# A change to a kernel

A Trainium2 kernel in Tile. Each change is traced through the code before it is run; then its result is given, and at the end why.

## The inputs

From the reference program:

~~~python
D_MODEL = 2048
BATCH = 1
SEQ = 512
DEPTH = 1
CHUNK = 64
N_META = 16
Q_BLOCK = 128
EPS = 1e-6
NEG_BIG = -1e30
MLA_HEADS = 8
Q_LORA = 512
KV_LORA = 512
NOPE_DIM = 128
ROPE_DIM = 64
V_DIM = 128
ROPE_THETA = 10000.0
SB_HEADS = 8
SB_HEAD_DIM = 128
A_WIDTH = MLA_HEADS * V_DIM
B_WIDTH = SB_HEADS * SB_HEAD_DIM
IN_SPLITS = (Q_LORA, KV_LORA, ROPE_DIM, B_WIDTH, B_WIDTH, B_WIDTH, D_MODEL, D_MODEL)
IN_COLS = sum(IN_SPLITS)
PEER_HEADS = 8
PEER_NKEYS = 128
PEER_N_EXPERTS = PEER_NKEYS * PEER_NKEYS
PEER_TOPK = 16
PEER_QDIM = 256
PEER_HALF = PEER_QDIM // 2
PEER_BLOCK = 128
kernel_name = "hybrid_mla_stickbreaking_peer_block"
_drawn_inputs = setup_inputs
def setup_inputs(seed: int = 0) -> dict:
    key = jax.random.key(seed)
    ks = jax.random.split(key, 20)
    f32 = jnp.float32
    def nrm(k, shape, scale):
        return jax.random.normal(k, shape, f32) * scale
    def gain(k, shape):
        return 1.0 + 0.05 * jax.random.normal(k, shape, f32)
    offsets = jax.random.randint(ks[1], (BATCH, 1), 0, 64) * CHUNK
    positions = (offsets + jnp.arange(SEQ, dtype=jnp.int32)[None, :]).astype(jnp.int32)
    return {
        "x": nrm(ks[0], (BATCH, SEQ, D_MODEL), 1.0),
        "positions": positions,
        "meta_tokens": nrm(ks[2], (N_META, D_MODEL), 1.0),
        "norm_mix_g": gain(ks[3], (DEPTH, D_MODEL)),
        "w_in": nrm(ks[4], (DEPTH, D_MODEL, IN_COLS), D_MODEL ** -0.5),
        "mla_q_norm_g": gain(ks[5], (DEPTH, Q_LORA)),
        "mla_w_uq": nrm(ks[6], (DEPTH, Q_LORA, MLA_HEADS * (NOPE_DIM + ROPE_DIM)), Q_LORA ** -0.5),
        "mla_kv_norm_g": gain(ks[7], (DEPTH, KV_LORA)),
        "mla_w_uk": nrm(ks[8], (DEPTH, KV_LORA, MLA_HEADS * NOPE_DIM), KV_LORA ** -0.5),
        "mla_w_uv": nrm(ks[9], (DEPTH, KV_LORA, MLA_HEADS * V_DIM), KV_LORA ** -0.5),
        "w_branch_a": nrm(ks[10], (DEPTH, A_WIDTH, D_MODEL), A_WIDTH ** -0.5),
        "w_branch_b": nrm(ks[11], (DEPTH, B_WIDTH, D_MODEL), B_WIDTH ** -0.5),
        "w_out": nrm(ks[12], (DEPTH, D_MODEL, D_MODEL), D_MODEL ** -0.5),
        "norm_ffn_g": gain(ks[13], (DEPTH, D_MODEL)),
        "peer_w_q": nrm(ks[14], (DEPTH, D_MODEL, PEER_HEADS * PEER_QDIM), D_MODEL ** -0.5),
        "peer_sub_keys": nrm(ks[15], (DEPTH, PEER_HEADS, 2, PEER_NKEYS, PEER_HALF), PEER_HALF ** -0.5),
        "peer_u": nrm(ks[16], (DEPTH, PEER_N_EXPERTS, D_MODEL), D_MODEL ** -0.5),
        "peer_v": nrm(ks[17], (DEPTH, PEER_N_EXPERTS, D_MODEL), 0.2),
        "final_norm_g": gain(ks[18], (D_MODEL,)),
    }
def setup_inputs(seed=0):
    import zlib
    import numpy as np
    out = dict(_drawn_inputs(seed))
    spreads = {}
    factors = {'mla_q_norm_g': 8.0, 'mla_kv_norm_g': 7.213, 'norm_ffn_g': 8.0}
    for name, (base, spread) in spreads.items():
        noise = np.random.default_rng([zlib.crc32(name.encode()), seed]).standard_normal(out[name].shape)
        drawn = base * np.exp(spread * noise) if base else spread * noise
        out[name] = __import__('jax').numpy.asarray(drawn.astype(out[name].dtype))
    for name, factor in factors.items():
        out[name] = (out[name] * factor).astype(out[name].dtype)
    return out
~~~

## The kernel

This version passes the check below. Parts that the changes do not touch are left out, as marked.

~~~python
import math
from contextlib import ExitStack
from itertools import islice
import numpy as np
import concourse.bass as bass
import concourse.tile as tile
from concourse import mybir
F32 = mybir.dt.float32
F32R = mybir.dt.float32r
BF16 = mybir.dt.bfloat16
F16 = mybir.dt.float16
I32 = mybir.dt.int32
U32 = mybir.dt.uint32
AF = mybir.ActivationFunctionType
ALU = mybir.AluOpType
AX = mybir.AxisListType
PSUM = bass.MemoryType.PSUM
DRAM = bass.MemoryType.DRAM
NOSYNC = mybir.DependencyInfo(mybir.DependencyClass.NoSync, mybir.DependencyReason.DATA)
SYNC = mybir.DependencyInfo(mybir.DependencyClass.Sync, mybir.DependencyReason.DATA)
P = 128
D = 2048
KC = D // P
SEQ = 512
META = 16
LEN = SEQ + META
XW = 576
EPS = 1e-6
NEG = -1e30
H = 8
QL = 512
ROPE = 64
NK = 128
NE = NK * NK
TOPK = 16
TA = SEQ - P
NS = 128, 32, 16, 8
NB = sum(NS[1:])
ND = TA - NB
BO = [sum(NS[i + 1:]) for i in range(len(NS))]
BC = [slice(ND + BO[i], ND + BO[i] + n) for i, n in enumerate(NS)]
NT = 3
GRP = 4
TB, TH = 32, 16
NBT = -(-ND // TH)
GW = 32768.0
QM, QS = 3, 5
NG = NK // GRP
STAY = (6, 7)
STEPS = [[(g, q) for q in ((0, 1, 2) if i % 2 == 0 else (3, 4, 5)) for g in (i - 1, i) if 0 <= g < NG] +
         [(i, q) for q in STAY if i < NG] for i in range(NG + 1)]
BLOCKS = [b for step in STEPS for b in step]
assert len(set(BLOCKS)) == len(BLOCKS) == 8 * NG
IN_SPLITS = (512, 512, 64, 1024, 1024, 1024, D, D)
OFFS = np.cumsum((0,) + IN_SPLITS)
CONST = {}
MIXER_CONST = ("perm", "freq", "sign", "halfpi")
EARLY_CONST = ("tri", "neg")
# ... lines 59 to 75 left out
    for part in range(3):
# ... lines 77 to 85 left out
CONST_ARR = _constants()
MLA_MASK = np.zeros((4, LEN + SEQ), np.float32)
# ... lines 88 to 90 left out
SELECT = np.concatenate([np.arange(P)[:, None] * n // P == np.arange(n)[None, :] for n in NS[1:]], axis=1).astype(np.float32)
GAINS = {"mix": (0, 16), "q": (16, 20), "kv": (20, 24), "ffn": (24, 40), "fin": (40, 56)}
FRONT = []
# ... lines 94 to 114 left out
FIDX = {n: i for i, n in enumerate(FRONT)}
# ... lines 116 to 122 left out
    def blk(w):
        n = w.shape[0] // P
        return np.ascontiguousarray(w.reshape(n, P, P).transpose(1, 0, 2)).reshape(P, n * P)
    def half(w, hf):
        return blk(w[hf * 1024:(hf + 1) * 1024])
# ... lines 128 to 175 left out
def _two_pi_pieces(scale):
    out, rest = [], 2.0 * math.pi * scale
    for _ in range(4):
        e = math.frexp(rest)[1]
        q = math.ldexp(math.floor(math.ldexp(rest, 11 - e)), e - 11)
        out.append(q)
        rest -= q
    return out
class Tail:
    def __init__(self, t, first):
        self.t, self.first = t, first
    def __getitem__(self, key):
        k, n = self.first + key[1].start // P, (key[1].stop - key[1].start) // P
        return self.t[:, k, SEQ - P:] if n == 1 else self.t[:, k:k + n, SEQ - P:]
def body(tc, nc, a, dbg=None):
    V, S, T, G, SP = nc.vector, nc.scalar, nc.tensor, nc.gpsimd, nc.sync
    top = ExitStack()
    cp = top.enter_context(tc.tile_pool(name="const", bufs=1, side="left"))
    wp = top.enter_context(tc.tile_pool(name="weights", bufs=3, side="left"))
    pp = top.enter_context(tc.tile_pool(name="psum", bufs=8, space=PSUM))
    dp = top.enter_context(tc.tile_pool(name="dram", bufs=1, space=DRAM))
    def ps_tile(name="ps"):
        return pp.tile([P, 512], F32, name=name, tag="ps")
    more = {"n": 0, "pool": None, "tails": None}
    def raw_half():
        return wp.tile([P, 1024], F32, name="wr", tag="wr", bufs=4)
    def wtile(src, eng=None, parts=False):
# ... lines 203 to 206 left out
        else:
            w_ = more["pool"] if more["pool"] is not None and more["n"] % 4 == 0 else wp
            hi = w_.tile([P, 1024], F32R, name="wh", tag="wh")
            lo = w_.tile([P, 1024], F32R, name="wl", tag="wl")
        def load(s):
            SP.dma_start(raw[:, s], src[:, s])
            r = raw[:, s].rearrange("p (k c) -> p k c", c=P) if isinstance(hi, Tail) else raw[:, s]
            more["last"] = S.activation(hi[:, s], r, AF.Copy)
            sub = (eng or V).tensor_sub(lo[:, s], r, hi[:, s].bitcast(F32))
            if eng is not G:
                more["lo"] = sub
# ... lines 218 to 221 left out
    def front(name, m=0, hf=0, eng=None, parts=False):
        return wtile(a["front"][FIDX[(name, m, hf)]], eng, parts)
    def mm3(ps, wh, wl, xh, xl, start, stop):
        T.matmul(ps, wl, xh, start=start, stop=False)
        T.matmul(ps, wh, xl, start=False, stop=False)
        T.matmul(ps, wh, xh, start=False, stop=stop)
    def split(hi, lo, src, eng=None):
        S.activation(hi, src, AF.Copy)
        return (eng or V).tensor_sub(lo, src, hi.bitcast(F32))
    def dump(name, ap):
        if dbg is not None and name in dbg:
            SP.dma_start(dbg[name], ap)
    def ln_exp(after=None):
        ins = S.preload_act_table_set("natural_log_exp_and_others")
        if after is not None:
            tc.add_manual_dep(ins.ins, after.ins.name, NOSYNC, reason="after the last function of another set")
    ln_exp()
    gn = cp.tile([P, 56], F32, name="gn")
    SP.dma_start(gn, a["gains"])
    csts = [cp.tile([P, CONST_ARR[0].shape[1]], F32, name="cst")]
    def C(k):
        return csts[CONST[k][0]][:, CONST[k][1]:CONST[k][2]]
    def gain(k):
        return gn[:, GAINS[k][0]:GAINS[k][1]]
    ident, ones = C("ident"), C("ones")
    gates = dp.tile([2, KC, P, SEQ], F32, name="gates")
    ht_d = dp.tile([KC, P, SEQ], F32, name="ht_d")
    gwb_d = dp.tile([NB, P], F32, name="gwb_d")
    eob_d = dp.tile([NB, P], I32, name="eob_d")
    xn_d = dp.tile([NB, D], F32, name="xn_d")
    xr_d = dp.tile([2, P, D], F32, name="xr_d")
    h_d = dp.tile([NG, P, GRP, ND], F32, name="h_d")
    g_d = dp.tile([NG, P, NBT, GRP, TH], F32, name="g_d")
    def rstd(out, ssq, n, dim, pool, tags=("rs_v", "rs_r", "rs_t"), bufs=None):
        w = n // (2 if n > 512 else 1)
        for c0 in range(0, n, w):
            ps = ps_tile()
            T.matmul(ps[:, :w], ones, ssq[:, c0:c0 + w], start=True, stop=True)
            if tags is None:
                v, r0, t = (x[:, :w] for x in pool)
            else:
                v = pool.tile([P, 512], F32, name="rs_v", tag=tags[0], bufs=bufs)
                r0 = pool.tile([P, 512], F32, name="rs_r", tag=tags[1], bufs=bufs)
                t = pool.tile([P, 512], F32, name="rs_t", tag=tags[2], bufs=bufs)
                v, r0, t = v[:, :w], r0[:, :w], t[:, :w]
            S.activation(t, ps[:, :w], AF.Ln, scale=1.0 / dim, bias=C("eps"))
            V.tensor_scalar(v, ps[:, :w], 1.0 / dim, EPS, ALU.mult, ALU.add)
            S.activation(r0, t, AF.Exp, scale=-0.5)
            V.tensor_mul(t, r0, r0)
            V.tensor_mul(t, t, v)
            V.tensor_scalar(t, t, -0.5, 1.5, ALU.mult, ALU.add)
            V.tensor_mul(out[:, c0:c0 + w], r0, t)
    mixer = ExitStack()
    mp = mixer.enter_context(tc.tile_pool(name="mixer", bufs=1, side="left"))
    csts.append(mp.tile([P, CONST_ARR[1].shape[1]], F32, name="cst_m"))
    tri_r = mp.tile([P, P], F32R, name="tri_r")
    ones_r = mp.tile([P, P], F32R, name="ones_r")
    bf = mp.tile([P, 2 * P], BF16, name="bf")
    ident_b, neg_b = bf[:, :P], bf[:, P:2 * P]
    cos_t = mp.tile([P, LEN], F32, name="cos_t")
    sin_t = mp.tile([P, LEN], F32, name="sin_t")
    yb = mp.tile([P, H, SEQ], F32, name="yb")
    low = ExitStack()
    lw = low.enter_context(tc.tile_pool(name="low", bufs=1, side="left", reuse_waits="tile"))
    cqs = lw.tile([P, 4, SEQ], F32, name="cqs")
    ckvs = lw.tile([P, 4, LEN], F32, name="ckvs")
    krs = lw.tile([P, LEN], F32, name="krs")
    stage = ExitStack()
    xp = stage.enter_context(tc.tile_pool(name="x", bufs=1, side="right"))
    xh = xp.tile([P, KC, XW], F32R, name="xh")[:, :, :LEN]
    xl = xp.tile([P, KC, XW], F32R, name="xl")[:, :, :LEN]
    rx = xp.tile([P, LEN], F32, name="rx")
    xp.tile([P, META], F32, name="pad_x")
    ssx = krs
    QC = [(META, SEQ)]
    KCOLS = [(0, 264), (264, 264)]
    def proj(name, m, cols):
        pss = [ps_tile() for _ in cols]
        for hf in range(2):
            wh, wl = front(name, m, hf)
            for k in range(8):
                kk = hf * 8 + k
                s = slice(k * P, (k + 1) * P)
                for ps, (c0, n) in zip(pss, cols):
                    mm3(ps[:, :n], wh[:, s], wl[:, s], xh[:, kk, c0:c0 + n], xl[:, kk, c0:c0 + n],
                        kk == 0, kk == KC - 1)
        return pss
    first = [ps_tile(), ps_tile()]
    with tc.tile_pool(name="load", bufs=3, side="right") as lp:
        nil = lp.tile([P, SEQ], BF16, name="nil", bufs=1)
        G.memset(nil, 0.0)
        ps = ps_tile()
        for _ in range(9):
            T.matmul(ps, nil[:, :P], nil, start=True, stop=True)
        def load_x(c):
            raw = lp.tile([P, LEN], F32, name="raw", bufs=KC)
            SP.dma_start(raw, a["xt"][c])
            more["xh"] = S.activation(xh[:, c], raw, AF.Copy, scale=gain("mix")[:, c:c + 1])
            more["xl"] = V.scalar_tensor_tensor(xl[:, c], raw, gain("mix")[:, c:c + 1], xh[:, c].bitcast(F32),
                                   ALU.mult, ALU.subtract)
            raws.append(raw)
# ... lines 323 to 338 left out
        for c, raw in enumerate(raws):
            sq = S.activation(ssx if c == 0 else raw, raw, AF.Square)
            tc.add_manual_dep(sq.ins, more["xh"].ins.name, NOSYNC, reason="after the parts")
            if c:
                add = V.tensor_add(ssx, ssx, raw)
                tc.add_manual_dep(add.ins, more["xl"].ins.name, NOSYNC, reason="after the parts")
# ... lines 345 to 348 left out
    ap_ = stage.enter_context(tc.tile_pool(name="sba", bufs=1, side="right"))
    csts.append(ap_.tile([P, 1344], F32, name="cst_e", tag="ex"))
# ... lines 351 to 354 left out
    def evac(dst, pss, cols):
        for ps, (c0, n) in zip(pss, cols):
            o = c0 - cols[0][0]
            ins = V.tensor_mul(dst[:, o:o + n], ps[:, :n], rx[:, c0:c0 + n])
        return ins
    def lora_sum(raw, n, tag):
        ssq = ap_.tile([P, LEN], F32, name="lssq", tag=tag, bufs=1)[:, :n]
        for m in range(4):
            if m == 0:
                G.tensor_mul(ssq, raw[:, m], raw[:, m])
            else:
                sq = ap_.tile([P, LEN], F32, name="lsq", tag="ex", bufs=1)[:, :n]
                G.tensor_mul(sq, raw[:, m], raw[:, m])
                G.tensor_add(ssq, ssq, sq)
        return ssq
    def lora_norm(raw, ssq, n, gk):
        r = ap_.tile([P, LEN], F32, name="lr", tag="ex", bufs=1)[:, :n]
        rstd(r, ssq, n, QL, ap_, ("spl", "vh", "vl"))
        for m in range(4):
            V.scalar_tensor_tensor(raw[:, m], raw[:, m], gain(gk)[:, m:m + 1], r, ALU.mult, ALU.mult)
# ... lines 375 to 383 left out
    SO = (0, 512, 912, 1184, 1328, 1344)
    SN = (512, 400, 272, 144, 16)
    SJ = (0, 112, 240, 368, 496)
    SG = ((0, (0,)), (512, (1,)), (912, (2, 3, 4)))
    kh = ap_.tile([P, 640], F32R, name="kh")
    kl = ap_.tile([P, 640], F32R, name="kl")
    vr = ap_.tile([P, 640], F32, name="vr")
# ... lines 391 to 395 left out
    def sb_q(h):
        qh = ap_.tile([P, SEQ], F32R, name="qh", bufs=2)
        ql = ap_.tile([P, SEQ], F32R, name="ql", bufs=2)
        qraw = vr[:, :SEQ]
        evac(qraw, proj("sq", h, QC), QC)
        split(qh, ql, qraw)
        qhl[h] = (qh, ql)
    def sb_k(h):
        kraw = ap_.tile([P, 1344], F32, name="kraw", tag="ex")[:, :LEN]
        evac(kraw, proj("sk", h, KCOLS), KCOLS)
        split(kh[:, :LEN], kl[:, :LEN], kraw)
    def sb_v(h):
        evac(vr, proj("sv", h, KCOLS), KCOLS)
    def sb_vt(h):
        vh = ap_.tile([P, 5, P], F32R, name="vh")
        vl = ap_.tile([P, 5, P], F32R, name="vl")
        for t0, n in ((0, 4), (4, 1)):
            ps = ps_tile()
            for j in range(n):
                T.transpose(ps[:, j * P:(j + 1) * P], vr[:, (t0 + j) * P:(t0 + j + 1) * P], ident)
            o = ps[:, :n * P].rearrange("p (j d) -> p j d", d=P)
            split(vh[:, t0:t0 + n], vl[:, t0:t0 + n], o)
        vhl[h] = (vh, vl)
    def sb_z(h):
        qh, ql = qhl.pop(h)
        zs = ap_.tile([P, 1344], F32, name="zs")
        ex = ap_.tile([P, 1344], F32, name="ex")
        sph = ap_.tile([P, 1344], F32R, name="sph")
        spl = ap_.tile([P, 1344], F32R, name="spl")
# ... lines 425 to 444 left out
        rsh = ap_.tile([P, 832], F32R, name="rsh")
        rsl = ap_.tile([P, 832], F32R, name="rsl")
# ... lines 447 to 449 left out
    def sb_c(h):
# ... lines 451 to 467 left out
        ah = ap_.tile([P, 1344], F32R, name="ah", tag="sph")
        al = ap_.tile([P, 1344], F32R, name="al", tag="spl")
        split(ah, al, zs)
        sp_hl[h] = (ah, al)
    def sb_av(h):
        ah, al = sp_hl.pop(h)
        vh, vl = vhl.pop(h)
        ps = ps_tile()
        for t in range(5):
            e = slice(SO[t], SO[t + 1])
            T.matmul(ps[:, SJ[t]:], vl[:, t], ah[:, e], start=(t == 0), stop=False)
            T.matmul(ps[:, SJ[t]:], vh[:, t], al[:, e], start=False, stop=False)
            if t:
                T.matmul(ps[:, SJ[t]:], vh[:, t], ah[:, e], start=False, stop=False)
        T.matmul(ps, vh[:, 0], ah[:, :512], start=False, stop=True)
        S.activation(yb[:, h], ps, AF.Copy)
    gate_todo = [(m, gi) for m in range(KC) for gi in range(2)]
    def gate(n):
        for _ in range(n):
            m, gi = gate_todo.pop(0)
            gt = ap_.tile([P, SEQ], F32, name="gt")
            ev = evac(gt, proj(("ga", "gb")[gi], m, QC), QC)
            S.dma_start(gates[gi, m], gt)
    def rotary():
        pi_ = ap_.tile([P, LEN], I32, name="pi_", tag="zs", bufs=1)
        ang = ap_.tile([P, LEN], F32, name="ang", tag="ex", bufs=1)
        k1 = ap_.tile([P, LEN], F32, name="k1", tag="sph", bufs=1)
        k0 = ap_.tile([P, LEN], F32, name="k0", tag="spl", bufs=1)
# ... lines 496 to 546 left out
    yp = yap.enter_context(tc.tile_pool(name="ya", bufs=1, side="right", reuse_waits="tile"))
    yah = yp.tile([P, H, SEQ], F32R, name="yah")
    yal = yp.tile([P, H, SEQ], F32R, name="yal")
    yp.tile([P, 16], F32, name="pad_ya")
    stage = ExitStack()
    lp = stage.enter_context(tc.tile_pool(name="mla", bufs=1, side="right", reuse_waits="tile"))
    cqh = lp.tile([P, 4, SEQ], F32R, name="cqh")
    cql = lp.tile([P, 4, SEQ], F32R, name="cql")
    ckh = lp.tile([P, 4, LEN], F32R, name="ckh")
    ckl = lp.tile([P, 4, LEN], F32R, name="ckl")
    kx = lp.tile([P, LEN], F32R, name="kx")
    kt = lp.tile([P, LEN], F32R, name="kt")
# ... lines 559 to 561 left out
    def rope(raw, cols):
        for c0, n in cols:
            r = raw[:, c0 - cols[0][0]:c0 - cols[0][0] + n]
            ps = ps_tile()
            T.matmul(ps[:, :n], C("perm"), r, start=True, stop=True)
            V.tensor_mul(ps[:, :n], ps[:, :n], sin_t[:, c0:c0 + n])
            G.tensor_mul(r, r, cos_t[:, c0:c0 + n])
            V.tensor_add(r, r, ps[:, :n])
    A, B, M = slice(0, ROPE), slice(ROPE, P), slice(ROPE, ROPE + 4)
# ... lines 571 to 574 left out
    masks = lp.tile([P, 1344], F32, name="masks", tag="pt", bufs=2)
    G.dma_start(masks[M, :LEN + SEQ], a["mla_mask"])
    low.close()
    lq = stage.enter_context(tc.tile_pool(name="rotary", bufs=1, side="left", reuse_waits="tile"))
    qt = [lq.tile([P, SEQ], F32R, name=n) for n in ("qt0", "qt1")]
# ... lines 580 to 582 left out
    def values(hf):
        vnh = lp.tile([P, 5, 512], F32R, name="vnh")
        vnl = lp.tile([P, 5, 512], F32R, name="vnl")
# ... lines 586 to 598 left out
    def lora(w, j, xh_, xl_, cols):
        wh, wl = w
        pss = [ps_tile() for _ in cols]
        for k in range(4):
            s = slice(j * 512 + k * P, j * 512 + (k + 1) * P)
            for ps, (c0, n) in zip(pss, cols):
                mm3(ps[:, :n], wh[:, s], wl[:, s], xh_[:, k, c0:c0 + n], xl_[:, k, c0:c0 + n], k == 0, k == 3)
        return pss
    vn, qk, pts = {}, {}, {}
    PO = (0, 144, 416, 816, 1344)
    def mla_r(hf):
        w = front("uqr", hf)
        for j in range(2):
            (ps,) = lora(w, j, cqh, cql, [(0, SEQ)])
            raw = lq.tile([P, SEQ], F32, name="qrr", bufs=2)
            S.activation(raw, ps, AF.Copy)
            qr[2 * hf + j] = raw
    def mla_rope(hp):
        raw = qr.pop(hp)
        rope(raw, QC)
        qx = [lq.tile([P, SEQ], F32R, name="qx", bufs=4) for _ in range(2)]
        st = lq.tile([P, SEQ], F32R, name="st")
# ... lines 621 to 628 left out
    def mla_p(h):
# ... lines 630 to 632 left out
        qnh = lp.tile([P, SEQ], F32R, name="qnh", bufs=2)
        qnl = lp.tile([P, SEQ], F32R, name="qnl", bufs=2)
        knh = lp.tile([P, LEN], F32R, name="knh", bufs=2)
        knl = lp.tile([P, LEN], F32R, name="knl", bufs=2)
        (ps,) = lora(qk["w"][0], hj, cqh, cql, [(0, SEQ)])
        split(qnh, qnl, ps)
        yield
        for ps, (c0, n) in zip(lora(qk["w"][1], hj, ckh, ckl, KCOLS), KCOLS):
# ... lines 641 to 643 left out
    def mla_s(h):
# ... lines 645 to 647 left out
        pt = lp.tile([P, PO[4]], F32, name="pt", bufs=2)
        for i in range(4):
# ... lines 650 to 652 left out
            mx = lp.tile([P, 2], F32, name="mx", bufs=2)
            sm = lp.tile([P, 2], F32, name="sm", bufs=2)
            nb = lp.tile([P, 1], F32, name="nb", bufs=2)
# ... lines 656 to 678 left out
    def mla_y(h):
        pt = pts.pop(h)
        hs = slice(h % 4 * P, (h % 4 + 1) * P)
        py = ps_tile()
        pend = None
        for b in (0, 4, 1, 2, 3, None):
            new = None
            if b is not None:
# ... lines 687 to 691 left out
                th = lp.tile([P, SEQ], F32R, name="th", bufs=2)
                tl_ = lp.tile([P, SEQ], F32R, name="tl_", bufs=2)
# ... lines 694 to 704 left out
    def run(*gens):
        gens = list(gens)
        while gens:
            for g in list(gens):
                if next(g, gens) is gens:
                    gens.remove(g)
# ... lines 711 to 716 left out
    AHEAD = 3
    ready = {}
    def branch_ahead():
        bh, bl = ([lp.tile([P, 4, n], F32R, name=x, tag=t)[:, :, :SEQ] for t, n in ((f"cq{p}", SEQ), (f"ck{p}", LEN))]
# ... lines 721 to 746 left out
    sp2 = stage.enter_context(tc.tile_pool(name="branch", bufs=1, side="right"))
    ys = [(yah, yal)]
    for n, y in (("b", yb),):
        yh_ = sp2.tile([P, H, SEQ], F32R, name=f"yh_{n}")
        yl_ = sp2.tile([P, H, SEQ], F32R, name=f"yl_{n}")
# ... lines 752 to 756 left out
    bp = merge.enter_context(tc.tile_pool(name="merge", bufs=1, side="left"))
    mgh = bp.tile([P, KC, SEQ], F32R, name="mgh")
    mgl = bp.tile([P, KC, SEQ], F32R, name="mgl")
    for m in range(KC):
        acc = []
        for name, yh_, yl_, gi in (("wa", *ys[0], 0), ("wb", *ys[1], 1)):
            gt = sp2.tile([P, SEQ], F32, name="g2", bufs=4)
# ... lines 764 to 780 left out
    xp_ = top.enter_context(tc.tile_pool(name="natural", bufs=1, side="right"))
    xg = xp_.tile([P, D], F32, name="xg")
    xgb = xp_.tile([P, D], F32, name="xgb")
    hgp = hgs.enter_context(tc.tile_pool(name="hg", bufs=1, side="right"))
    hgh = hgp.tile([P, KC, SEQ], F32R, name="hgh")
    hgl = hgp.tile([P, KC, SEQ], F32R, name="hgl")
    rh_ = hgp.tile([P, SEQ], F32, name="rh_")
    gr_last = hgp.tile([P, 2, P], F32, name="gr_last")
    rcol = hgp.tile([P, 1], F32, name="rcol")
    rcolb = hgp.tile([P, 4], F32, name="rcolb")
    rcol2 = hgp.tile([P, 1], F32, name="rcol2")
    with tc.tile_pool(name="outp", bufs=2, side="right") as op:
        late = []
        def natural(m, gr):
            pt_ = ps_tile()
            for j, (x_, w) in enumerate(((xg, P), (xgb, NB))):
                T.transpose(pt_[:w, j * P:(j + 1) * P], gr[:, j, :w], ident)
                S.activation(x_[:w, m * P:(m + 1) * P], pt_[:w, j * P:(j + 1) * P], AF.Copy)
        for m in range(KC):
            xr = op.tile([P, SEQ], F32, name="xr", bufs=3)
# ... lines 801 to 811 left out
            if m == KC - 1:
                sq = op.tile([P, SEQ], F32, name="hsq")
# ... lines 814 to 817 left out
            if m < KC - 1:
                sq = rh_ if m == 0 else op.tile([P, SEQ], F32, name="hsq")
# ... lines 820 to 822 left out
            gr = op.tile([P, 2, P], F32, name="gr") if m < KC - 1 else gr_last
# ... lines 824 to 833 left out
    rp = rt.enter_context(tc.tile_pool(name="routes", bufs=1, side="left"))
    act = rp.tile([P, P], F32, name="act")
    gw_all = rp.tile([P, 4, P], F32, name="gw_all")
    eo = rp.tile([P, P], I32, name="eo")
    actb = rp.tile([P, NB], F32, name="actb")
    gwb = rp.tile([P, NB], F32, name="gwb")
    eob = rp.tile([P, NB], I32, name="eob")
    stage = ExitStack()
    rk = stage.enter_context(tc.tile_pool(name="rank", bufs=1, side="right"))
    lists = rk.tile([P, D], F32, name="lists")
    v1, i1 = (lists[:, c * D // 2:(c + 1) * D // 2].rearrange("p (t h k) -> p t h k", t=4, h=16) for c in range(2))
    i1 = i1.bitcast(U32)
    def top16(vals, idx, src, n):
        wk = rk.tile([P, NK], F32, name="wk")[:, :n]
        V.max(vals[:, :8], src)
        V.max_index(idx[:, :8], vals[:, :8], src)
        V.match_replace(wk, vals[:, :8], src, -3.0e38)
        V.max(vals[:, 8:], wk)
        V.max_index(idx[:, 8:], vals[:, 8:], wk)
    tables = rk.tile([P, 2, TOPK, 4], F16, name="tables")
# ... lines 854 to 856 left out
    er = rk.tile([P, P], I32, name="er")
    keys = {}
    def spread_rows():
        for (o, _), t0, n in zip(cuts, BO[1:], NS[1:]):
            for to, src in ((eob, eob_d), (gwb, gwb_d)):
                SP.dma_start(to[:, o:o + n], src[t0:t0 + n].rearrange("t (r k) -> (t r) k", r=P // n))
    cuts = [(sum(NS[1:i]), sum(NS[1:i + 1])) for i in range(1, len(NS))]
    def copies(dst, t0, n):
        SP.dma_start(dst, xn_d[t0:t0 + n, None, :].to_broadcast([n, P // n, D]))
    def route(ti, n, pool):
        tv = pool.tile([P, H, TOPK], F32, name="tv", bufs=1)
        ef = keys[ti] = pool.tile([P, 2, H, TOPK], F32, name="ef", bufs=1)
        for h0 in range(0, H, n):
            hs = slice(2 * h0, 2 * (h0 + n))
            vv, ii = (t[:, ti, hs].rearrange("p (h c) k -> p h c k", c=2) for t in (v1, i1))
            i1f = pool.tile([P, 2 * TOPK * 4], F16, name="i1f", bufs=1)[:, :2 * TOPK * n]
            i1f = i1f.rearrange("p (c a h) -> p c a h", c=2, a=TOPK)
            V.tensor_copy(i1f.rearrange("p c a h -> p h c a"), ii)
            cand = pool.tile([P, 512], F32, name="cand", bufs=1)[:, :n * 112].rearrange("p (h x) -> p h x", x=112)
# ... lines 876 to 879 left out
            step = pool.tile([P, TOPK * 4], F16, name="step", bufs=1)[:, :TOPK * n].rearrange("p (a h) -> p a h", h=n)
# ... lines 881 to 883 left out
            tp = pool.tile([P, 4, TOPK], U32, name="tp", bufs=1)[:, :n]
# ... lines 885 to 887 left out
            pf, pb = (pool.tile([P, TOPK * 4], F16, name=x, bufs=1)[:, :TOPK * n].rearrange("p (k h) -> p k h", h=n)
                      for x in ("pf", "pb"))
            tmp = pool.tile([P, 512], F32, name="tmp", tag="cand", bufs=1)[:, :2 * n * TOPK]
# ... lines 891 to 902 left out
            for c, (place, key, op_) in enumerate(((pf, step, ALU.is_ge), (pb, i1f[:, 1], ALU.is_equal))):
                oh = pool.tile([P, 512], F32, name="oh", tag="cand", bufs=1).bitcast(F16)[:, :TOPK * TOPK * n]
# ... lines 905 to 910 left out
                for h in range(0, n, 2):
                    V.reduce_sum(ef[:, c, h0 + h:h0 + h + 2], oh[:, :, :, h:h + 2].rearrange("p k a h -> p h k a"), axis=AX.X)
                    if ti == 3 and c and h == n - 2:
                        e_ = pool.tile([P, n, TOPK], F32, name="e_", bufs=1)
# ... lines 915 to 922 left out
        sm = pool.tile([P, H], F32, name="gsum", bufs=1)
        V.reduce_sum(sm, gw, axis=AX.X)
        V.reciprocal(sm, sm)
        V.tensor_tensor(gw, gw, sm[:, :, None].to_broadcast(sh2), ALU.mult)
        if ti == NT - 1:
            e_ = pool.tile([P, H, TOPK], F32, name="e_", bufs=1)
            V.scalar_tensor_tensor(e_, ef[:, 0], float(NK), ef[:, 1], ALU.mult, ALU.add)
            V.tensor_copy(er, e_.rearrange("p h k -> p (h k)"))
            b0 = ND - (NT - 1) * P
            SP.dma_start(eob_d, er[b0:])
            SP.dma_start(gwb_d, gw_all[b0:, NT - 1])
    early = route(3, 2, rk)
    NR = sum(NS)
    slots = [[(i, k) for k in range(n)] for i, n in enumerate(NS)]
    NU = 204
    EARLY = 20
    todo = [("u", *s) for i in range(3) for s in slots[i]]
    todo += [("v", *s) for s in slots[0][:NU - NR]] + [("u", *s) for s in slots[3]]
    todo += [("v", *s) for s in slots[3] + slots[0][NU - NR:NU - NR + 44] + slots[2] + slots[0][NU - NR + 44:] + slots[1]]
    PACE = (0, 14, 60, NK - 0.5), (EARLY, 37, 104, NU)
    PACE_V = (0, 64, 488), (0, 20, 2 * NR - NU)
    OWN = NU - 16
    xs, ys = [xg, xgb, lists, lists], [xg, xgb]
    acts = [act] + [actb[:, a:b] for a, b in cuts]
    gws = [gw_all[:, 3]] + [gwb[:, a:b] for a, b in cuts]
    eos = [eo] + [eob[:, a:b] for a, b in cuts]
    rcols = [rcol] + [rcolb[:, j:j + 1] for j in range(len(cuts))]
    gs = {"sent": 0, "done": 0, "pool": None, "gated": False, "six": None, "third": False, "x": 1, "rows": None, "vi": None, "early": None}
    rows = {}
    def send():
        n = gs["sent"]
        src, part, k = todo[n]
        if gs["gated"] and gs["six"] is None:
            gs["six"] = n
        if gs["vi"] is None:
# ... lines 958 to 962 left out
        if tag == "row0":
            row = gs["early"].tile([P, D], F32, name="row", tag=tag, bufs=1)
        elif tag != "rows":
            row = gs["vi"].tile([P, D], F32, name="row", tag=tag)
        elif gs["pool"] is not None and n % 4 == 0 and n >= NU + 8:
            row = gs["pool"].tile([P, D], F32, name="row", bufs=1)
        else:
            row = gs["rows"].tile([P, D], F32, name="row")
# ... lines 971 to 974 left out
    def row_step(mark, lead):
# ... lines 976 to 978 left out
        (src, part, k), row = todo[n], rows.pop(n)
        w = acts[part][:, k:k + 1]
        if src == "u":
            assert part < 2 or gs["x"] == part
            ins = V.scalar_tensor_tensor(row, row, 1.0, xs[part], ALU.mult, ALU.mult, accum_out=w)
        else:
            y = ys[min(part, 2)]
            if part > 1:
                row = row.rearrange("p (c d) -> p c d", d=P)
            if k == 0:
# ... lines 989 to 991 left out
        tc.add_manual_dep(ins.ins, mark.ins.name, NOSYNC, reason="keeps the gathers spread")
        gs["done"] += 1
        if gs["done"] == sum(NS[:3]) + 8:
            gs["x"] = 3
            SP.dma_start(lists, xr_d[1])
        if src == "u" and k == NS[part] - 1:
            S.activation(acts[part], acts[part], AF.Gelu, scale=rcols[part])
            V.tensor_mul(acts[part], acts[part], gws[part])
    def u_products(e, beside=lambda hf: None):
        ps = ps_tile()
        for hf in range(2):
            wh, wl = wtile(a["ut"][2 * e + hf])
            for kc in range(8):
                s = slice(kc * P, (kc + 1) * P)
                kk = hf * 8 + kc
                mm3(ps[:, :ND], wh[:, s], wl[:, s], hgh[:, kk, :ND], hgl[:, kk, :ND], kk == 0, kk == KC - 1)
            beside(hf)
        return ps
    normed = ExitStack()
    xn = normed.enter_context(tc.tile_pool(name="normed", bufs=KC, side="left"))
    with tc.tile_pool(name="score", bufs=2, side="right") as sp_:
        raws = []
        gs["early"] = sp_
        def raw_in():
            t = xn.tile([P, ND], F32, name="xn")
            G.dma_start(t, ht_d[len(raws)][:, :ND])
            raws.append(t)
        sk = {}
        def scores(hc, qh, ql):
            ps = ps_tile()
            skh, skl = sk[hc // 8]
            s = slice(hc % 8 * P, (hc % 8 + 1) * P)
            for ti in range(4):
                t = slice(ti * P, (ti + 1) * P)
                mm3(ps[:, t], qh[:, t], ql[:, t], skh[:, s], skl[:, s], True, True)
            sc = sp_.tile([P, 4, NK], F32, name="sc", bufs=3)
            S.activation(sc, ps.rearrange("p (t n) -> p t n", n=NK), AF.Copy)
            for ti in (3, 2, 0, 1):
                top16(v1[:, ti, hc], i1[:, ti, hc], sc[:, ti], NK)
            if hc % 4 == 3:
                for _ in range(10):
                    next(early, None)
# ... lines 1034 to 1037 left out
        for hc in range(16):
# ... lines 1039 to 1049 left out
            qh = sp_.tile([P, SEQ], F32R, name="pqh")
            ql = sp_.tile([P, SEQ], F32R, name="pql")
# ... lines 1052 to 1056 left out
            if hc == 1:
# ... lines 1058 to 1061 left out
                gs["rows"] = rt.enter_context(tc.tile_pool(name="rows", bufs=3, side="left"))
            if hc < 2:
                V.tensor_mul(ps[:, :ND], ps[:, :ND], rh_[:, :ND])
            if hc == 0:
                natural(*last_natural)
                S.dma_start(xn_d, xgb[:NB])
            more["dve"] = split(qh, ql, ps)
            late.append((hc, qh, ql))
            if hc == 1:
                V.memset(rh_[:, :ND], 1.0)
            if hc == 4:
                pt_ = ps_tile()
                rr = sp_.tile([P, 4, NK], F32, name="sc", bufs=3)
                T.transpose(pt_[:, :P], rh_[:, TA:], ident)
                for j, (t, n) in enumerate(zip(BC[1:], NS[1:])):
                    V.tensor_copy(rr[:, j].rearrange("p (t r) -> p t r", r=P // n), rh_[:, t, None].to_broadcast([P, n, P // n]))
                    T.transpose(pt_[:, (j + 1) * P:(j + 2) * P], rr[:, j], ident)
                V.tensor_copy(rcol, pt_[:, :1])
                pt2 = ps_tile()
                T.transpose(pt2[:, :P], rh_[:, TA - P:TA], ident)
                V.tensor_copy(rcol2, pt2[:, :1])
                for j in range(len(NS) - 1):
                    V.tensor_copy(rcolb[:, j:j + 1], pt_[:, (j + 1) * P:(j + 1) * P + 1])
            if hc:
                scores(*late.pop(0))
            if hc == 6:
                copies(xgb, BO[1], NS[1])
            if hc in (9, 12):
                copies(xr_d[hc // 3 - 3], BO[hc // 3 - 1], NS[hc // 3 - 1])
            if hc in (0, 5):
                wr_ = raw_half()
                skh = sp_.tile([P, 1024], F32R, name="skh")
                skl = sp_.tile([P, 1024], F32R, name="skl")
                SP.dma_start(wr_, a["front"][FIDX[("sub", len(sk), 0)]])
                split(skh, skl, wr_)
                sk[len(sk)] = (skh, skl)
            if hc == 4:
                for _ in range(2):
                    send()
# ... lines 1101 to 1105 left out
    vi = rt.enter_context(tc.tile_pool(name="vi", bufs=2, side="left"))
    gs["vi"] = vi
    def hin_tile():
        return vi.tile([P, D], F32, name="hin", tag="hin")[:, :GRP * ND].rearrange("p (j t) -> p j t", t=ND)
    up = stage.enter_context(tc.tile_pool(name="up", bufs=2, side="left"))
# ... lines 1111 to 1116 left out
    more_oh = up.tile([P, 2, 2, P, 2], F16, name="more_oh", bufs=1)
    ohs = [x[:, i] for x in (rh_.bitcast(F16).rearrange("p (i c k t) -> p i c k t", i=2, c=2, t=2), more_oh) for i in range(2)]
    wos = up.tile([P, 4, 2, P, 2], F16, name="wos", bufs=1)
    piece = more_oh.rearrange("p i c k t -> p (i c k t)")[:, :P]
    wt_low = er.bitcast(F32)
    def after_gelu(ins, part=False):
        if part:
            tc.add_manual_dep(ins.ins, more["last"].ins.name, NOSYNC, reason="not before its block's weights")
        if "gelu" in more:
            tc.add_manual_dep(ins.ins, more["gelu"].ins.name, NOSYNC, reason="not before its block")
    def gates_of(ti):
        ef = keys[ti]
        ps = ps_tile()
        for j, src in enumerate((ef[:, 0].rearrange("p h k -> p (h k)"), ef[:, 1].rearrange("p h k -> p (h k)"),
                                 gw_all[:, ti])):
# ... lines 1132 to 1165 left out
    def gate_out(hold=3):
        for _ in range(min(2, len(banks))):
# ... lines 1168 to 1171 left out
            if o == 0:
                gb["now"] = [vi.tile([P, TB // TH, NK // 2, TH], F32, name="gb", tag="gin") for _ in range(2)]
# ... lines 1174 to 1184 left out
    def routing():
        for ti in (2, 0, 1):
            yield from route(ti, 4, rk)
            routed.append(ti)
            while routed:
                yield
# ... lines 1191 to 1206 left out
    def group_g(g):
        gt = vi.tile([P, D], F32, name="gin", tag="gin")[:, :NBT * GRP * TH]
        gt = gt.rearrange("p (b j t) -> p b j t", j=GRP, t=TH)
        SP.dma_start(gt, g_d[g])
        return gt
    held = {}
    def group_in(g):
        if g not in held:
            ht = hin_tile()
            SP.dma_start(ht, h_d[g])
            held[g] = [ht, group_g(g)]
    def follows(ins, what):
        tc.add_manual_dep(ins.ins, more["lo"].ins.name, NOSYNC, reason=what)
    def gated(h, g):
        n = ND // TH
        q = h[:, :, :n * TH].rearrange("p j (b t) -> p b j t", t=TH)
        follows(V.tensor_mul(q, q, g[:, :n]), "not before its loads are due")
        q = h[:, :, n * TH:]
        follows(V.tensor_mul(q, q, g[:, n, :, :ND - n * TH]), "not before its loads are due")
    def rows_due(pos):
        while gs["done"] < np.interp(pos, PACE[0], PACE[1]):
            n = gs["done"]
            row_step(more["lo"], 7 if gs["six"] is not None and gs["six"] + 5 <= n < OWN - 7 else 5 if n < OWN - 5 else 3)
    more["tails"] = [(Tail(hgh, k), Tail(hgl, k)) for k in (0, 8)]
    for e in range(NK):
# ... lines 1232 to 1238 left out
        def beside(hf):
            next(gate_steps, None)
            if hf == 0:
                rows_due(e)
            for _ in range(hf if e < 8 else 1 if e < 24 or e % 2 else hf):
                if next(steps, steps) is steps and not gs["third"]:
                    gs["third"], gs["x"] = True, 2
                    SP.dma_start(lists, xr_d[0])
# ... lines 1247 to 1252 left out
        hb = up.tile([P, ND], F32, name="hb")
        more["gelu"] = S.activation(hb, ps[:, :ND], AF.Gelu)
        S.dma_start(h_d[g][:, e % GRP], hb)
        if e == NK - 5:
            gated(*held[0])
            parts = {0: [vi.tile([P, D], F32R, name=x, tag=t)[:, :GRP * ND].rearrange("p (j t) -> p j t", t=ND)
# ... lines 1259 to 1268 left out
    ap2 = fin.enter_context(tc.tile_pool(name="acc", bufs=1, side="right", reuse_waits="tile"))
    vp = fin.enter_context(tc.tile_pool(name="vp", bufs=2, side="left", reuse_waits="tile"))
    more["pool"] = fin.enter_context(tc.tile_pool(name="weights_v", bufs=1, side="left", reuse_waits="tile"))
    acc = ap2.tile([P, KC, SEQ], F32, name="acc")
    ys.append(acc[:, :, TA:])
    select = ap2.tile([P, NB], F32, name="select")
    last_sums = ap2.tile([P, KC, NS[3]], F32, name="last_sums")
    SP.dma_start(select, a["select"])
    def gather_sums(y, cols, sel):
        n = cols.stop - cols.start
        for c0 in range(0, KC, 8):
            ps = ps_tile()
            for c in range(8):
                T.matmul(ps[:, c * n:(c + 1) * n], y(c0 + c), sel, start=True, stop=True)
            V.tensor_add(acc[:, c0:c0 + 8, cols], acc[:, c0:c0 + 8, cols],
                         ps[:, :8 * n].rearrange("p (c t) -> p c t", t=n))
    def group_split(g):
        parts[g] = [vp.tile([P, GRP, ND], F32R, name=x, bufs=3) for x in ("vah", "val")]
        split(*parts[g], held.pop(g)[0])
    n = 0
    gs["pool"] = vp
    ssf = ap2.tile([P, SEQ], F32, name="ssf")
    rf = ap2.tile([P, SEQ], F32, name="rf")
    def fin_add(c, t0, t1, first):
        t = slice(t0, t1)
        sq = ssf if first else vp.tile([P, SEQ], F32, name="fsq", bufs=1)
        S.activation(sq[:, t], acc[:, c, t], AF.Square)
        if not first:
            V.tensor_add(ssf[:, t], ssf[:, t], sq[:, t])
    def fin_out(t0, t1):
        sc = vp.tile([P, D], F32, name="sc", tag="row", bufs=1).rearrange("p (k t) -> p k t", t=SEQ)
        rstd(rf[:, t0:t1], ssf[:, t0:t1], t1 - t0, D, [sc[:, k] for k in range(3)], None)
        for c0, n in ((0, 1), (1, 2), (3, 3), (6, 3), (9, 3), (12, 2), (14, 1), (15, 1)):
            for c in range(c0, c0 + n):
                V.scalar_tensor_tensor(acc[:, c, t0:t1], acc[:, c, t0:t1], gain("fin")[:, c:c + 1],
                                       rf[:, t0:t1], ALU.mult, ALU.mult)
            SP.dma_start(a["out"][c0:c0 + n, :, t0:t1].rearrange("k p t -> p k t"), acc[:, c0:c0 + n, t0:t1])
    banks_of, begun, done = {}, {STAY[0] * 2 + c for c in range(4)}, []
    def residual(c, dst, t):
        ld = S.dma_start(dst, ht_d[c][:, t])
        tc.add_manual_dep(ld.ins, more["last"].ins.name, NOSYNC, reason="keeps the loads spread")
    at = 0
    for i, step in enumerate(STEPS):
# ... lines 1312 to 1322 left out
        for qi, (g, q8) in enumerate(step):
            wh, wl = wtile(a["vb"][at])
            at += 1
            if i + 1 < NG and qi == QM:
                gated(*held[i + 1])
            if qi == 0 and 3 <= i < 15:
                hres = vp.tile([P, ND], F32, name="hres", bufs=1)
                residual(i - 3, hres, slice(0, ND))
                residual(i - 3, acc[:, i - 3, ND:TA], slice(ND, TA))
            if qi == 0 and 15 <= i < 19:
                residual(i - 3, acc[:, i - 3, :TA], slice(0, TA))
            if (i, qi) == (5, 0):
                assert NU + NS[3] < gs["done"] and gs["sent"] < NU + NS[3] + 44
                ps = ps_tile()
                for c in range(KC):
                    T.matmul(ps[:, c * NS[3]:(c + 1) * NS[3]], acc[:, c, TA:], select[:, cuts[2][0]:], start=True, stop=True)
                V.tensor_copy(last_sums, ps[:, :KC * NS[3]].rearrange("p (c t) -> p c t", t=NS[3]))
            if (i, qi) == (20, 0):
                assert gs["done"] > NU + NS[3] + 44 + NS[2]
                gather_sums(lambda c: acc[:, c, TA:], BC[2], select[:, cuts[1][0]:cuts[1][1]])
                V.tensor_add(acc[:, :, BC[3]], acc[:, :, BC[3]], last_sums)
            if qi in (0, 3) and 21 <= i < 29:
                c = 2 * (i - 21) + qi // 3
                residual(c, acc[:, c, TA:], slice(TA, SEQ))
            if qi == 6 and 3 <= i < 15:
                follows(V.tensor_add(acc[:, i - 3, :ND], acc[:, i - 3, :ND], hres), "not before its load is due")
            if i + 1 < NG and qi == (QS if i else 4):
                group_split(i + 1)
                if i + 2 < NG:
# ... lines 1352 to 1383 left out
def kernel(**inputs):
# ... lines 1385 to 1388 left out
    aps = {k: nc.dram_tensor(k, v.shape, mybir.dt.from_np(v.dtype), kind="ExternalInput").ap()
           for k, v in arrays.items()}
    aps["out"] = nc.dram_tensor("out", (KC, P, SEQ), F32, kind="ExternalOutput").ap()
# ... lines 1392 to 1397 left out
~~~

## The check

Each version is built for the chip and then run in the instruction-level simulator with its race detector on. The run must end, and the outputs must be finite and agree with the reference within bounds. A version can fail by a data race, a semaphore race, a deadlock, NaN or inf, wrong values, a read of memory that it has not written, or a refusal by the build. The simulator fills memory that was never written with NaN and refuses most reads of bytes that still belong to an earlier tile. Tile gives a tile its slot at its first write; tiles of one tag take their slots in the order in which the code first writes them, while other ready work may be reordered; a deadlock over slots is found when the kernel is built.

## Change 1, to the kernel above

~~~diff
--- before.py
+++ after.py
@@ -34,7 +34,7 @@
 NE = NK * NK
 TOPK = 16
 TA = SEQ - P
-NS = 128, 32, 16, 8
+NS = 128, 32, 16, 8, 4
 NB = sum(NS[1:])
 ND = TA - NB
 BO = [sum(NS[i + 1:]) for i in range(len(NS))]
@@ -249,7 +249,7 @@
     gwb_d = dp.tile([NB, P], F32, name="gwb_d")
     eob_d = dp.tile([NB, P], I32, name="eob_d")
     xn_d = dp.tile([NB, D], F32, name="xn_d")
-    xr_d = dp.tile([2, P, D], F32, name="xr_d")
+    xr_d = dp.tile([3, P, D], F32, name="xr_d")
     h_d = dp.tile([NG, P, GRP, ND], F32, name="h_d")
     g_d = dp.tile([NG, P, NBT, GRP, TH], F32, name="g_d")
     def rstd(out, ssq, n, dim, pool, tags=("rs_v", "rs_r", "rs_t"), bufs=None):
@@ -934,15 +934,17 @@
     early = route(3, 2, rk)
     NR = sum(NS)
     slots = [[(i, k) for k in range(n)] for i, n in enumerate(NS)]
-    NU = 204
+    NU = 210
     EARLY = 20
     todo = [("u", *s) for i in range(3) for s in slots[i]]
-    todo += [("v", *s) for s in slots[0][:NU - NR]] + [("u", *s) for s in slots[3]]
-    todo += [("v", *s) for s in slots[3] + slots[0][NU - NR:NU - NR + 44] + slots[2] + slots[0][NU - NR + 44:] + slots[1]]
-    PACE = (0, 14, 60, NK - 0.5), (EARLY, 37, 104, NU)
+    todo += [("v", *s) for s in slots[0][:10]] + [("u", *s) for s in slots[3]]
+    todo += [("v", *s) for s in slots[0][10:NU - NR]] + [("u", *s) for s in slots[4]]
+    todo += [("v", *s) for s in slots[4] + slots[0][NU - NR:NU - NR + 16] + slots[3]
+             + slots[0][NU - NR + 16:NU - NR + 52] + slots[2] + slots[0][NU - NR + 52:] + slots[1]]
+    PACE = (0, 14, 60, NK - 0.5), (EARLY, 38, 108, NU)
     PACE_V = (0, 64, 488), (0, 20, 2 * NR - NU)
     OWN = NU - 16
-    xs, ys = [xg, xgb, lists, lists], [xg, xgb]
+    xs, ys = [xg, xgb, lists, lists, lists], [xg, xgb]
     acts = [act] + [actb[:, a:b] for a, b in cuts]
     gws = [gw_all[:, 3]] + [gwb[:, a:b] for a, b in cuts]
     eos = [eo] + [eob[:, a:b] for a, b in cuts]
@@ -991,9 +993,10 @@
                 ins = V.scalar_tensor_tensor(y, row, w, y, ALU.mult, ALU.add)
         tc.add_manual_dep(ins.ins, mark.ins.name, NOSYNC, reason="keeps the gathers spread")
         gs["done"] += 1
-        if gs["done"] == sum(NS[:3]) + 8:
-            gs["x"] = 3
-            SP.dma_start(lists, xr_d[1])
+        for nxt, at in ((3, sum(NS[:3]) + 4), (4, sum(NS[:4]) + 14)):
+            if gs["done"] == at:
+                gs["x"] = nxt
+                SP.dma_start(lists, xr_d[nxt - 2])
         if src == "u" and k == NS[part] - 1:
             S.activation(acts[part], acts[part], AF.Gelu, scale=rcols[part])
             V.tensor_mul(acts[part], acts[part], gws[part])
@@ -1073,20 +1076,21 @@
                 pt_ = ps_tile()
                 rr = sp_.tile([P, 4, NK], F32, name="sc", bufs=3)
                 T.transpose(pt_[:, :P], rh_[:, TA:], ident)
+                pt2 = ps_tile()
+                T.transpose(pt2[:, :P], rh_[:, TA - P:TA], ident)
                 for j, (t, n) in enumerate(zip(BC[1:], NS[1:])):
                     V.tensor_copy(rr[:, j].rearrange("p (t r) -> p t r", r=P // n), rh_[:, t, None].to_broadcast([P, n, P // n]))
-                    T.transpose(pt_[:, (j + 1) * P:(j + 2) * P], rr[:, j], ident)
+                    T.transpose((pt_, pt2)[j % 2][:, (j // 2 + 1) * P:(j // 2 + 2) * P], rr[:, j], ident)
                 V.tensor_copy(rcol, pt_[:, :1])
-                pt2 = ps_tile()
-                T.transpose(pt2[:, :P], rh_[:, TA - P:TA], ident)
                 V.tensor_copy(rcol2, pt2[:, :1])
                 for j in range(len(NS) - 1):
-                    V.tensor_copy(rcolb[:, j:j + 1], pt_[:, (j + 1) * P:(j + 1) * P + 1])
+                    o = (j // 2 + 1) * P
+                    V.tensor_copy(rcolb[:, j:j + 1], (pt_, pt2)[j % 2][:, o:o + 1])
             if hc:
                 scores(*late.pop(0))
             if hc == 6:
                 copies(xgb, BO[1], NS[1])
-            if hc in (9, 12):
+            if hc in (9, 12, 15):
                 copies(xr_d[hc // 3 - 3], BO[hc // 3 - 1], NS[hc // 3 - 1])
             if hc in (0, 5):
                 wr_ = raw_half()
@@ -1272,7 +1276,7 @@
     acc = ap2.tile([P, KC, SEQ], F32, name="acc")
     ys.append(acc[:, :, TA:])
     select = ap2.tile([P, NB], F32, name="select")
-    last_sums = ap2.tile([P, KC, NS[3]], F32, name="last_sums")
+    last_sums = [ap2.tile([P, KC, n], F32, name="last_sums") for n in NS[3:]]
     SP.dma_start(select, a["select"])
     def gather_sums(y, cols, sel):
         n = cols.stop - cols.start
@@ -1331,16 +1335,21 @@
                 residual(i - 3, acc[:, i - 3, ND:TA], slice(ND, TA))
             if qi == 0 and 15 <= i < 19:
                 residual(i - 3, acc[:, i - 3, :TA], slice(0, TA))
-            if (i, qi) == (5, 0):
-                assert NU + NS[3] < gs["done"] and gs["sent"] < NU + NS[3] + 44
+            if (i, qi) in ((2, 4), (6, 4)):
+                part = 4 if i == 2 else 3
+                first, last = [todo.index((src, part, k)) for src, k in (("v", 0), ("v", NS[part] - 1))]
+                follow = [x for x in range(last, len(todo)) if todo[x][1] in (2, 3) and x > last][0]
+                assert last < gs["done"] and gs["sent"] <= follow, (gs["done"], gs["sent"], last, follow)
                 ps = ps_tile()
+                m = NS[part]
                 for c in range(KC):
-                    T.matmul(ps[:, c * NS[3]:(c + 1) * NS[3]], acc[:, c, TA:], select[:, cuts[2][0]:], start=True, stop=True)
-                V.tensor_copy(last_sums, ps[:, :KC * NS[3]].rearrange("p (c t) -> p c t", t=NS[3]))
+                    T.matmul(ps[:, c * m:(c + 1) * m], acc[:, c, TA:], select[:, cuts[part - 1][0]:cuts[part - 1][1]], start=True, stop=True)
+                V.tensor_copy(last_sums[part - 3], ps[:, :KC * m].rearrange("p (c t) -> p c t", t=m))
             if (i, qi) == (20, 0):
-                assert gs["done"] > NU + NS[3] + 44 + NS[2]
+                assert gs["done"] > todo.index(("v", 2, NS[2] - 1))
                 gather_sums(lambda c: acc[:, c, TA:], BC[2], select[:, cuts[1][0]:cuts[1][1]])
-                V.tensor_add(acc[:, :, BC[3]], acc[:, :, BC[3]], last_sums)
+                for b, sums in zip(BC[3:], last_sums):
+                    V.tensor_add(acc[:, :, b], acc[:, :, b], sums)
             if qi in (0, 3) and 21 <= i < 29:
                 c = 2 * (i - 21) + qi // 3
                 residual(c, acc[:, c, TA:], slice(TA, SEQ))
~~~

### Trace

1. The diff, hunk by hunk.
- `NS` gains a 4, which alters `NB`, `ND`, `BO`, `BC` and every tile sized by them.
- `xr_d` goes from 2 to 3 DRAM blocks.
- - `NU`, `todo` and `PACE` set the gather order and pace. `xs` now has 5 entries.
- `row_step` reloads `lists` from `xr_d[1]` and `xr_d[2]` at new counts.
- At hc == 4, the transposes of `rr` alternate between banks `pt_` and `pt2`.
- `copies` also runs at hc == 15.
- `last_sums` becomes a list of two tiles made in pool `acc`.
- The collection of tail sums moves from (5, 0) to (2, 4) and (6, 4), and the adds at (20, 0) become a loop.

2. Shapes. NB = 60, ND = 324, BO = [60, 28, 12, 4, 0]. The slices BC[1..4] are 352:384, 336:352, 328:336 and 324:328, so together they cover 324:384. NBT = ceil(324/16) = 21, as for 328. In `gated`, n = 20 and the remainder is 4 columns. `cuts` = (0,32), (32,48), (48,56), (56,60). `rcolb` is `[P, 4]`, so its fourth column exists. `b0` = 324 - 256 = 68, and `er[68:]` has 60 rows, matching `eob_d`. In `spread_rows` with n = 4, r = 32 and k = 4, giving 128 rows by 4 columns into `eob[:, 56:60]`. These agree.

3. Could the fourth part overrun `rr` or a bank? `rr` is `[P, 4, NK]` and j runs over 0..3. The destinations are `pt_[:,128:256]`, `pt2[:,128:256]`, `pt_[:,256:384]` and `pt2[:,256:384]`, inside 512 columns. The reads use `o = (j // 2 + 1) * P` in the same bank. PE overwrites without accumulating here, so cleared bits in a shared bank cost nothing. `rcol2` still reads column 0 of `pt2`, from `T.transpose(pt2[:, :P], rh_[:, TA - P:TA], ident)`. All bytes read are written.

4. Copies. hc = 9, 12, 15 give `xr_d[0]` with BO[2], `xr_d[1]` with BO[3], and `xr_d[2]` with `BO[4]` = 0 and n = 4. The source `[4, 32, D]` fills 128 rows. `range(16)` does reach 15, so `xr_d[2]` is written before the block loop reads it.

5. Does `todo` hold each row once? NR = 188 and NU - NR = 22.
- u parts 0..2 take 0..175, v0 rows 0..9 take 176..185, u3 takes 186..193, v0 rows 10..21 take 194..205, and u4 takes 206..209. That is NU = 210.
- v4 takes 210..213, v0 22..37 takes 214..229, v3 takes 230..237, v0 38..73 takes 238..273, v2 takes 274..289, v0 74..127 takes 290..343, and v1 takes 344..375.
- The total is 376 = 2 * NR, complete.

6. Is `lists` replaced too early? The first reload is at done = 180, after u2 ends at 176 and before u3 at 186. The second is at 198, after u3 ends at 194 and before u4 at 206. Each `gs["x"]` matches `assert part < 2 or gs["x"] == part`. Part 2 needs `gs["third"]` before row 160. By PACE that row is due near e = 94, where it was near 98. The number of generator steps is in left-out lines, so this margin cannot be settled.

7. Tail accumulation. `ys[min(part, 2)]` sends parts 4, 3 and 2 to `acc[:, :, TA:]` in turn. The start at k == 0 is left out. `STEPS` has 5 blocks at i = 0 and 8 at each i from 1 to 31, so (2, 4) begins at block 17, (6, 4) at 49 and (20, 0) at 157. The loop that drives `PACE_V` is left out; its limit of 488 against 256 blocks suggests two positions a block.
- At position 34, about 11 rows are due, so done is near 221. That is above 213, and `sent` near 224 stays at or below 230.
- At position 98, done is near 242, above 237, and `sent` is well below 274.
- At position 314, done is near 316, above 289.

The assertions plausibly hold, and the tail is read between its users.

8. Who holds the sums between those points? The line is `last_sums = [ap2.tile([P, KC, n], F32, name="last_sums") for n in NS[3:]]`. `ap2` was opened with `bufs=1`. Neither tile has its own `tag` or `bufs`, and both carry one name. Does one name mean one slot ring? The kernel relies on that: `qx` is made twice in a comprehension with `name="qx", bufs=4`, and `hb` is made once per `e` in a pool of two buffers. Where two tiles without their own `tag` or `bufs` must live together in a one-buffer pool, the names differ, as in `for n in ("qt0", "qt1")`. So the two `last_sums` tiles share one slot of 16 * 8 * 4 = 512 bytes.

9. Lives of the two tiles. `last_sums[1]` (4 columns) is first written at (2, 4) by `V.tensor_copy(last_sums[part - 3], ...)`. `last_sums[0]` (8 columns) is first written at (6, 4). The slot goes to [1] first. It is freed only after the last accessor of [1], the second trip of `for b, sums in zip(BC[3:], last_sums)` at (20, 0). The copy at (6, 4) therefore waits for an add at (20, 0). The first trip of that loop reads [0], so it needs the copy at (6, 4).

10. Can the add that reads [1] go ahead of the add that reads [0]? They write `acc[:, :, 324:328]` and `acc[:, :, 328:336]` over all 16 rows. The columns are disjoint, but the strided spans interleave. If dependencies follow spans, the add of [1] waits for the add of [0], which waits for the copy, which waits for the slot: a closed cycle. If they follow exact elements, the add could go first, with the copy at (6, 4) put off across up to 14 steps of Vector work. The `ps` bank of (6, 4) would stay held meanwhile, beside the four STAY banks. The printed lines fix neither reading. An escape needs that exact tracking and that long reordering together.

11. Could the shared slot give stale or wrong sums instead? The slot is handed over only after release, so [1] is not overwritten while live. The failure form is a wait, found at the build.

12. Remaining places. The residual load of `acc[:, c, ND:TA]` covers 324:384, so both sum slices sit on loaded bytes for c = 0..11, and `acc[:, c, :TA]` covers the rest before step 20. `select[:, 56:60]` and `select[:, 48:56]` are valid 4- and 8-column operands, and `[:, :KC * m]` is at most 128 columns of a bank. PSUM is read by Vector, which is legal.

13. Weighing. Index arithmetic, gather order and bank layout all close. The one fault found is two overlapping lives in one `last_sums` slot, where the later tile's first write waits for a read placed after its own reader. The expected outcome is a slot deadlock reported when the kernel is built. The smaller doubt is that precise tracking lets the read of [1] move ahead, in which case the version would pass.

Verdict before the run: it deadlocks (chance of passing: 9 in 100).

### Result

The version passed the check. It also gave the right result on a Trainium2 chip.

## Why change 1 passed

A near version read memory that it had not written, or went out of bounds:

~~~text
RuntimeError: Attempt to read data for sbuf tensor actb_10666 (id: 1176) accessed memory that's potentially conflicting with
  - mgh_8320 (line 758, 
~~~

From that version to this one:

~~~diff
--- before.py
+++ after.py
@@ -994,8 +994,8 @@
         tc.add_manual_dep(ins.ins, mark.ins.name, NOSYNC, reason="keeps the gathers spread")
         gs["done"] += 1
-        for part, at in ((3, sum(NS[:3]) + 4), (4, sum(NS[:4]) + 14)):
+        for nxt, at in ((3, sum(NS[:3]) + 4), (4, sum(NS[:4]) + 14)):
             if gs["done"] == at:
-                gs["x"] = part
-                SP.dma_start(lists, xr_d[part - 2])
+                gs["x"] = nxt
+                SP.dma_start(lists, xr_d[nxt - 2])
         if src == "u" and k == NS[part] - 1:
             S.activation(acts[part], acts[part], AF.Gelu, scale=rcols[part])
~~~

The place that could most easily break is the end of `row_step`. The change adds a loop there, between `(src, part, k), row = todo[n], rows.pop(n)` and the test `if src == "u" and k == NS[part] - 1:`. In Python a loop target keeps its last value, so a target called `part` would leave 4 there after every row.

In the near version that happens. The test becomes `k == 3`, already true on the fourth row of part 0. `S.activation(acts[part], ...)` then takes `acts[4]`, columns 56:60 of `actb`, long before any u row of part 4 writes them. The message names exactly such a read: `actb`, on bytes that conflict with the earlier tile `mgh`. It does not print the reading instruction; that activation is the likely one.

This version's `nxt` leaves `part` as unpacked. Each part gets its Gelu after its own last u row. The inner `at` is local to `row_step`, so the block counter `at = 0` in `body` is untouched. The deciding rule is Python's scoping, seen in the code.

The tail reuse also holds: part 4 ends at row 213, before part 3 starts at 230, and the collections at (2, 4) and (6, 4) carry assertions that the build met.

The trace in hindsight. Steps 8 to 11 carried the forecast. Step 8 quoted `last_sums = [ap2.tile([P, KC, n], F32, name="last_sums") for n in NS[3:]]` and took one shared slot. Step 10 leaned on span-wide dependencies without evidence, while naming the escape itself. Columns 324:328 and 328:336 of `acc` are disjoint, so nothing in the data orders the two adds. Other ready work may be reordered, and the add of `last_sums[1]` can precede the add of `last_sums[0]` and free the slot. The pass shows that no cycle was found. Whether this reordering or separate slots did it, no run shows. The 9 given was too sure for a fault resting on one undecided reading.

No step checked the names in the new loop. Step 6 read the counts 180 and 198 correctly but never asked what `part` holds at the Gelu test right after the loop, where `nxt` closes the risk. The row ranges in step 5 and the block starts in step 7 recount correctly.

To carry over. When a loop is added inside a function, check each loop target against names that later lines still read, here `part`. When two one-buffer tiles overlap only through reads of disjoint regions, check whether data truly orders those reads before forecasting a slot deadlock.
